# A change to a kernel

A Trainium2 kernel in raw Bass. Each change is traced through the code before it is run; then its result is given, and at the end why.

## The inputs

From the reference program:

~~~python
D_MODEL = 1024
BATCH = 1
SEQ = 512
DEPTH = 2
DEC_BATCH = 1
DEC_SEQ = 64
PAST_LEN = 1024
CHUNK = 64
MIX = D_MODEL
A_HEADS = 8
A_KV_HEADS = 2
A_HEAD_DIM = (MIX // 2) // A_HEADS
WINDOW = 128
WINDOW_CHUNKS = WINDOW // CHUNK
ROPE_THETA = 500000.0
ROPE_DIM = A_HEAD_DIM // 4
M_HEADS = 4
M_HEAD_DIM = (MIX // 2) // M_HEADS
D_FF = 4 * D_MODEL
NORM_EPS = 1e-6
NEG = -1e30
A_Q = A_HEADS * A_HEAD_DIM
A_KV = A_KV_HEADS * A_HEAD_DIM
M_W = M_HEADS * M_HEAD_DIM
IN_COLS = A_Q + 2 * A_KV + 4 * M_W + 2 * M_HEADS
kernel_name = 'hymba_mlstm_swa_sink_streaming_step'
_drawn_inputs = setup_inputs
def setup_inputs(seed: int = 0) -> dict:
    key = jax.random.key(seed)
    ks = jax.random.split(key, 20)
    f32 = jnp.float32
    nrm = lambda k, s: jax.random.normal(k, s, dtype=f32)
    gate_b = jnp.concatenate([
        0.1 * nrm(ks[9], (DEPTH, M_HEADS)),
        jnp.linspace(3.0, 6.0, M_HEADS, dtype=f32)[None, :] + 0.1 * nrm(ks[10], (DEPTH, M_HEADS))], axis=-1)
    return {
        'x_prompt': nrm(ks[0], (BATCH, SEQ, D_MODEL)),
        'x_sample': nrm(ks[1], (DEC_BATCH, DEC_SEQ, D_MODEL)),
        'cache_k': nrm(ks[2], (DEPTH, DEC_BATCH, WINDOW, A_KV_HEADS, A_HEAD_DIM)),
        'cache_v': nrm(ks[3], (DEPTH, DEC_BATCH, WINDOW, A_KV_HEADS, A_HEAD_DIM)),
        'state_C': 0.1 * nrm(ks[4], (DEPTH, DEC_BATCH, M_HEADS, M_HEAD_DIM, M_HEAD_DIM)),
        'state_n': 0.1 * nrm(ks[5], (DEPTH, DEC_BATCH, M_HEADS, M_HEAD_DIM)),
        'state_m': 0.5 * nrm(ks[6], (DEPTH, DEC_BATCH, M_HEADS)),
        'norm1_g': 1.0 + 0.02 * nrm(ks[7], (DEPTH, D_MODEL)),
        'w_in': nrm(ks[8], (DEPTH, D_MODEL, IN_COLS)) * D_MODEL ** -0.5,
        'gate_b': gate_b,
        'attn_sink': 0.5 * nrm(ks[11], (DEPTH, A_HEADS)),
        'mnorm_g': 1.0 + 0.02 * nrm(ks[12], (DEPTH, M_W)),
        'w_out': nrm(ks[13], (DEPTH, MIX, D_MODEL)) * MIX ** -0.5,
        'norm2_g': 1.0 + 0.02 * nrm(ks[14], (DEPTH, D_MODEL)),
        'w_up': nrm(ks[15], (DEPTH, D_MODEL, D_FF)) * D_MODEL ** -0.5,
        'w_down': nrm(ks[16], (DEPTH, D_FF, D_MODEL)) * D_FF ** -0.5,
        'final_g': 1.0 + 0.02 * nrm(ks[17], (D_MODEL,)),
    }
def setup_inputs(seed=0):
    import zlib
    import numpy as np
    out = dict(_drawn_inputs(seed))
    spreads = {}
    factors = {'attn_sink': 8.0, 'mnorm_g': 5.29, 'final_g': 8.245, 'norm2_g': 2.972}
    for name, (base, spread) in spreads.items():
        noise = np.random.default_rng([zlib.crc32(name.encode()), seed]).standard_normal(out[name].shape)
        drawn = base * np.exp(spread * noise) if base else spread * noise
        out[name] = __import__('jax').numpy.asarray(drawn.astype(out[name].dtype))
    for name, factor in factors.items():
        out[name] = (out[name] * factor).astype(out[name].dtype)
    return out
~~~

## The kernel

This version passes the check below. Parts that the changes do not touch are left out, as marked.

~~~python
from contextlib import ExitStack
import concourse.bass as bass
from concourse import mybir
F32 = mybir.dt.float32
F32R = mybir.dt.float32r
ALU = mybir.AluOpType
ACT = mybir.ActivationFunctionType
AX = mybir.AxisListType
P = 128
DM = 1024
KT = DM // P
SEQ, DEC = 512, 64
T = SEQ + DEC
HALF = T // 2
DEPTH = 2
L = 64
# ... lines 17 to 19 left out
WIN = 128
AH, AG, AD = 8, 2, 64
# ... lines 22 to 29 left out
FF = 4 * DM
GROUPS = FF // DM
EPS = 1e-6
A_SCALE = float(AD) ** -0.5
K_SCALE = float(MD) ** -0.5
ROPE_DIM = AD // 4
# ... lines 36 to 42 left out
S_MLP = 31
SLOTS = S_MLP + GROUPS * KT
TILES = SLOTS + 8
# ... lines 46 to 51 left out
def constants():
# ... lines 53 to 56 left out
    half = ROPE_DIM // 2
# ... lines 58 to 82 left out
def hymba_step(nc, inputs, outs):
    (x_prompt, x_sample, cache_k, cache_v, state_C, state_n, state_m, norm1_g, w_in, gate_b,
     attn_sink, mnorm_g, w_out, norm2_g, w_up, w_down, final_g, const) = inputs
    (y_prompt, y_sample, p_k, p_v, p_C, p_n, p_m, s_k, s_v, s_C, s_n, s_m) = outs
    with ExitStack() as ctx:
        def sem(name):
            return ctx.enter_context(nc.semaphore(name))
# ... lines 90 to 101 left out
        xg = place("xg", [P, KT, T], where=top[0])
# ... lines 103 to 105 left out
        hid_h = place("hid_h", [P, KT, T], F32R)
        hl_off = top[0]
        hid_l = place("hid_l", [P, KT, T], F32R)
# ... lines 109 to 121 left out
        rms = place("rms", [P, T])
        ssum = place("ssum", [P, T])
        tmp_off = top[0]
        tmp = [place(f"tmp{i}", [P, T]) for i in range(3)]
        sqr = tmp[2]
        stage = place("stage", [P, 2, KT * 2 * P])
        w_hi = place("w_hi", [P, 2, KT * P], F32R)
        w_lo = place("w_lo", [P, 2, KT * P], F32R)
# ... lines 130 to 132 left out
        ident, ones = io[:, 0:P], io[:, P:2 * P]
# ... lines 134 to 137 left out
        last_sq = place("last_sq", [P, T], where=xl_off)
# ... lines 139 to 172 left out
        eps_col = small[:, 0:1]
        sink_c = [small[:, 8 + AJ * l:8 + AJ * (l + 1)] for l in range(DEPTH)]
        nsink_c = [small[:, 16 + AJ * l:16 + AJ * (l + 1)] for l in range(DEPTH)]
        bi_c = [small[0:MH, 24 + l:25 + l] for l in range(DEPTH)]
        ms_c = [small[0:MH, 26 + l:27 + l] for l in range(DEPTH)]
        bf_c = [small[32:32 + MH, 24 + l:25 + l] for l in range(DEPTH)]
        att_s = small[:, 32:64]
        def gain(n, k):
            r = 2 * DEPTH if n == 2 * DEPTH else n // 2 + (DEPTH if n % 2 else 0)
            return gains[:, r * KT + k:r * KT + k + 1]
        psum = ctx.enter_context(nc.psum_tensor("psum", [P, 8, 512], F32))
        acc = [psum[:, 2 * i:2 * i + 2, 0:HALF] for i in range(2)]
# ... lines 185 to 191 left out
        s_hi, s_lo = sem("s_hi"), sem("s_lo")
        s_gz = sem("s_gz")
        s_tile = sem("s_tile")
        s_evac = sem("s_evac")
# ... lines 196 to 201 left out
        s_r0 = sem("s_r0")
        s_sum, s_ss, s_rms = sem("s_sum"), sem("s_ss"), sem("s_rms")
# ... lines 204 to 221 left out
        s_dn = sem("s_dn")
        s_tv, s_vev, s_tk, s_kev, s_wv = sem("s_tv"), sem("s_vev"), sem("s_tk"), sem("s_kev"), sem("s_wv")
        s_e, s_ex, s_swp, s_sw, s_nd = sem("s_e"), sem("s_ex"), sem("s_swp"), sem("s_sw"), sem("s_nd")
        s_bc, s_qw, s_nq, s_nm = sem("s_bc"), sem("s_qw"), sem("s_nq"), sem("s_nm")
        s_dsq, s_hsq, s_em, s_mx = sem("s_dsq"), sem("s_hsq"), sem("s_em"), sem("s_mx")
        s_nu, s_nn, s_u, s_st = sem("s_nu"), sem("s_nn"), sem("s_u"), sem("s_st")
        s_ssm, s_s2, s_rs, s_hm, s_hmh, s_hmd = (sem("s_ssm"), sem("s_s2"), sem("s_rs"), sem("s_hm"), sem("s_hmh"),
# ... lines 229 to 234 stand in the diff
            return s if s < S_WOA else (S_WOA + 2 * (s - S_WOA) if s < S_MLP else s + 8)
        def end_tile(g):
            return TILES * (g // SLOTS) + tile_of(g % SLOTS + 1)
        landed, got = {}, [0, 0]
        for n in range(PAIRS * DEPTH):
            got[n % 2] += 16 * {2: 4, 3: 4, 12: 2, 13: 2}.get(n % PAIRS, 1)
            landed[n] = got[n % 2]
        fills = {}
        def plan_fills(kind, first, end, steps, counts, at_last):
            u = first
            for c in range(steps):
                for i, n in enumerate(at_last if c == steps - 1 else counts):
# ... lines 247 to 271 left out
        def x_ready(n, k):
# ... lines 273 to 275 left out
            return s_evac, TILES * l + (S_WOA + 8 if second else TILES - 8) + k + 1
# ... lines 277 to 284 left out
        def pair_cols(p):
            return slice(p * P, p * P + rows(p))
# ... lines 287 to 301 left out
        def _(sp):
            sp.dma_start(io[:], const[:, C_ID:C_ID + 2 * P]).then_inc(s_const, 16)
            zf = z[:, :, :].rearrange("p a t -> p (a t)")
            sp.dma_start(zf[0:DEC, 4 * DM:5 * DM], x_sample[0]).then_inc(s_xsin, 16)
            xp = zf[:, 0:4 * DM].rearrange("p (t c) -> p t c", t=4)
            def load_x(q):
                rows2, cols = slice(q % 2 * 2, q % 2 * 2 + 2), slice(q // 2 * 512, (q // 2 + 1) * 512)
                sp.dma_start(xp[:, rows2, cols], x_prompt[0, q % 2 * 2 * P:(q % 2 + 1) * 2 * P, cols].rearrange(
# ... lines 310 to 312 left out
            sp.wait_ge(s_xsin, 16)
            for l in range(DEPTH):
                for p in range(S_MLP // 2 + 1):
                    n = PAIRS * l + p
                    if p >= 2:
                        sp.wait_ge(s_lo, SLOTS * l + 2 * (p - 2) + 1)
                    elif l:
                        sp.wait_ge(s_lo, SLOTS * l - 2 + 2 * p)
                    dst = stage[:, n % 2, :]
                    if p == 0:
                        sp.dma_start(dst[:, 0:KT * P].rearrange("p (k c) -> p k c", k=KT),
# ... lines 324 to 327 left out
                    elif p in (2, 3):
                        d5 = dst.rearrange("p (k q g c) -> p k q g c", k=KT, q=2, g=AG)
                        for q in range(2):
                            for g in range(AG):
                                col = g * AJ * AD + (2 * (p - 2) + q) * AD
                                sp.dma_start(d5[:, :, q, g, :], w_in[l, :, col:col + AD].rearrange(
                                    "(k p) c -> p k c", p=P)).then_inc(s_ld[n % 2], 16)
                    elif p < 12:
                        col = COL_K if p == 1 else (COL_MK, COL_MQ, COL_MO, COL_MV)[(p - 4) // 2] + (p % 2) * 2 * P
                        sp.dma_start(dst.rearrange("p (k c) -> p k c", k=KT),
                                     w_in[l, :, col:col + 2 * P].rearrange("(k p) c -> p k c", p=P)).then_inc(s_ld[n % 2], 16)
                        if n == 1:
                            sp.dma_start(rstage[:], const[:, C_R:C_R + R_COLS]).then_inc(s_rc, 16)
                    else:
                        cols = slice((p % 2) * 4 * P, (p % 2 + 1) * 4 * P)
                        d3 = dst.rearrange("p (k c) -> p k c", k=AJ)
                        if p < 14:
                            for g in range(AG):
                                sp.dma_start(d3[g * AD:(g + 1) * AD], w_out[l, g * AJ * AD:(g + 1) * AJ * AD, cols].rearrange(
                                    "(j p) c -> p j c", p=AD)).then_inc(s_ld[n % 2], 16)
                        else:
                            sp.dma_start(d3, w_out[l, AQ:, cols].rearrange("(k p) c -> p k c", p=P)).then_inc(s_ld[n % 2], 16)
                slot_m = SLOTS * l + S_MLP
                with sp.Fori(0, GROUPS) as g:
                    for pi in range(4):
                        if pi < 2:
                            sp.wait_ge(s_lo, slot_m - 2 + 8 * g + 2 * pi)
                        else:
                            sp.wait_ge(s_uw, 4 * (UP * l + 4 * g + pi - 2) + 4)
                        sp.dma_start(raw_of(pi), w_up[l, :, bass.ds(g * DM + pi * 2 * P, 2 * P)].rearrange(
                            "(k p) c -> p k c", p=P)).then_inc(s_ld[pi % 2], 16)
                    for d in range(4):
                        if d < 2:
                            sp.wait_ge(s_uw, 4 * (UP * l + 4 * g + d + 2) + 4)
                        else:
# ... lines 363 to 372 stand in the diff
            chain = [0]
            def link(ins):
                chain[0] += 1
                ins.then_inc(s_pool, 1)
                pool.wait_ge(s_pool, chain[0])
            def squares(n):
                if n:
                    pool.wait_ge(s_ss, n)
                tiles = (KT if n < 2 * DEPTH else KT - 1) if n else 3
                for k in range(tiles):
                    pool.wait_ge(*x_ready(n, k))
                    if k == 0:
                        link(nc.gpsimd.tensor_tensor(ssum[:], x[:, k, :], x[:, k, :], ALU.mult))
                    else:
                        link(nc.gpsimd.tensor_tensor(sqr[:], x[:, k, :], x[:, k, :], ALU.mult))
                        last = nc.gpsimd.tensor_tensor(ssum[:], ssum[:], sqr[:], ALU.add)
                        if k < tiles - 1:
                            link(last)
                last.then_inc(s_sum, 1)
            squares(0)
            for l in range(DEPTH):
                for p in range(NP):
# ... lines 395 to 400 left out
                    nc.gpsimd.tensor_tensor(wsv[0:r, :, 0:MD], vtok[0:r], w.to_broadcast([r, MH, MD]), ALU.mult).then_inc(s_wv, 1)
                    if p:
                        pool.wait_ge(s_nq, (NP - 1) * l + p)
                        nc.gpsimd.tensor_tensor(nq[0:r, :, 0:r], nq[0:r, :, 0:r], sw[0:r, :, 0:r], ALU.add).then_inc(s_dn, 1)
                squares(2 * l + 2)
        @block.scalar
        def _(act):
            chain = [0]
            def link(ins):
                chain[0] += 1
                ins.then_inc(s_act, 1)
                act.wait_ge(s_act, chain[0])
            A = nc.scalar.activation
            zf = z[:, :, :].rearrange("p a t -> p (a t)")
            def split(g):
                if g >= SLOTS * DEPTH:
                    return
                l, s = g // SLOTS, g % SLOTS
                n = PAIRS * l + (s + 1) // 2
                act.wait_ge(s_ld[n % 2], landed[n])
                if g >= 2:
                    act.wait_ge(s_tile, end_tile(g - 2))
                if s == 0:
                    act.wait_ge(s_gz, 2)
                    A(w_hi[:, g % 2, :].rearrange("p (k a b) -> p k a b", k=KT, b=32)[:, :, 0:2, 0:MH],
                      gate_raw(n), ACT.Copy).then_inc(s_hi, 1)
                    return
                k = KT if s < S_WOA or s >= S_MLP else 4
                A(w_hi[:, g % 2, :].rearrange("p (k c) -> p k c", k=k),
                  stage[:, n % 2, :].rearrange("p (k q c) -> p k q c", k=k, q=2)[:, :, (s + 1) % 2, :],
                  ACT.Copy).then_inc(s_hi, 1)
            def norm_tile(n, k):
                act.wait_ge(*x_ready(n, k))
                A(xh[:, k, :], x[:, k, :], ACT.Copy, scale=gain(n, k)).then_inc(s_xh, 1)
            def whole_tile(n, k):
                A(xn[k // 4][:, k % 4, :], x[:, k, :], ACT.Copy, scale=gain(n, k)).then_inc(s_xn, 1)
            def round_sums(l, n, b, lo=0, hi=4):
                act.wait_ge(s_tf, 7 * l + n)
                if b == 1:
                    A(th[:, b, lo:hi, :], t2f[:, lo:hi, :], ACT.Copy, scale=-1.0).then_inc(s_th, 1)
                else:
                    A(th[:, b, lo:hi, :], tf[:, b, lo:hi, :], ACT.Copy).then_inc(s_th, 1)
            def rms_of(n):
                act.wait_ge(s_ss, n + 1)
# ... lines 445 to 447 left out
                A(two(tmp[0][:]), psum[:, 4:6, 0:HALF], ACT.Identity, bias=eps_col, scale=1.0 / DM).then_inc(s_r0, 1)
# ... lines 449 to 457 left out
            with nc.allow_non_contiguous_dma(reason="a few bytes"):
                act.dma_start(small[0:MH, 24:24 + DEPTH], gate_b[:, 0:MH].rearrange("l h -> h l")).then_inc(s_sml, 16)
                act.dma_start(small[32:32 + MH, 24:24 + DEPTH], gate_b[:, MH:].rearrange("l h -> h l")).then_inc(s_sml, 16)
                act.dma_start(small[0:MH, 26:26 + DEPTH], state_m.rearrange("l b h -> (b h) l")).then_inc(s_sml, 16)
            def copy_x(k):
                act.wait_ge(s_xT, 2 + k)
                A(x[:, k, 0:SEQ], psum[:, k, :], ACT.Copy).then_inc(s_x0a, 1)
# ... lines 465 to 476 left out
            for k in range(3, KT):
                A(z[:, 2 + k - 3, :], x[:, k, :], ACT.Square).then_inc(s_sqa, 1)
            act.wait_ge(s_rc, 16)
            A(rconst[:], rstage[:], ACT.Copy).then_inc(s_rcon, 1)
            for l in range(DEPTH):
# ... lines 482 to 501 left out
                A(row(3, 1), row(2, 1), ACT.Ln, bias=1.0).then_inc(s_g1, 1)
# ... lines 503 to 509 left out
                A(vwin[:, 4:8, :], psum[:, 6, :].rearrange("p (n c) -> p n c", n=4), ACT.Copy).then_inc(s_seta, 1)
# ... lines 511 to 513 left out
                act.dma_start(s_k[l, 0].rearrange("t g d -> t (g d)"), kout[0:DEC, 1, :]).then_inc(s_kvo, 16)
                act.dma_start(p_v[l, 0].rearrange("t g d -> t (g d)"), vwin[:, SAMPLE - 2, :]).then_inc(s_kvo, 16)
                act.dma_start(s_v[l, 0].rearrange("t g d -> t (g d)"), vwin[0:DEC, SAMPLE, :]).then_inc(s_kvo, 16)
                def fill(kind, c, i):
                    for s in slots_done(kind, c, i):
                        split(g0 + s + 2)
                        if S_MO <= s < S_MV:
                            act.wait_ge(s_evac, TILES * l + s + 1)
                            A(z[:, 12 + s - S_MO, :], z[:, 12 + s - S_MO, :], ACT.Exp, scale=-1.0).then_inc(s_moe, 1)
                fill("s", 0, 0)
                for c in range(NC):
# ... lines 525 to 528 left out
                    for j in range(AJ):
                        A(prob[:, j, 0:nk], psum[:, 4 + j // 2, (j % 2) * (WIN + L):(j % 2) * (WIN + L) + nk], ACT.Exp,
                          bias=att_s[:, 4 + j:5 + j], scale=A_SCALE, accum_out=att_s[:, 8 + j:9 + j])
                    act.wait_ge(s_sn, a + 1)
                    A(att_s[:, 16:16 + AJ], att_s[:, 12:12 + AJ], ACT.Exp).then_inc(s_p, 1)
# ... lines 534 to 555 left out
                def scores_exp(p):
                    r = rows(p)
                    act.wait_ge(s_e, NP * l + p + 1)
                    A(eexp[0:r, :, 0:r], ch(5, p)[0:r], ACT.Exp).then_inc(s_ex, 1)
                def token_major(p, dst, arrived, done):
                    r = rows(p)
                    act.wait_ge(arrived, NP * l + p + 1)
                    A(dst[0:r], psum[0:r, 7, :].rearrange("p (h d) -> p h d", h=MH), ACT.Copy).then_inc(done, 1)
                def finish(p):
                    act.wait_ge(s_hm, NP * l + p + 1)
                    A(hid_h[:, MH:2 * MH, pair_cols(p)], tt(tmp[2], p), ACT.Copy).then_inc(s_hmh, 1)
# ... lines 567 to 573 left out
                for p in range(NP):
# ... lines 575 to 580 left out
                    A(hsq[:, :, 0:r], ch(6, p), ACT.Square).then_inc(s_hsq, 1)
                    act.wait_ge(s_nd, a + 1)
                    A(dsq[:, :, 0:r], ch(4, p), ACT.Square, scale=EPS ** 0.5).then_inc(s_dsq, 1)
# ... lines 584 to 591 left out
                    A(tt(tmp[1], p), rstd[:, :, 0:r], ACT.Square, scale=0.5 ** 0.5).then_inc(s_rs, 1)
# ... lines 593 to 604 left out
                def up_hi_raw(g, pi):
                    act.wait_ge(*up_loaded(l, g, pi))
                    A(w_tile(w_hi, slot_m), raw_of(pi)[:, :, 0:P], ACT.Copy).then_inc(s_uh, 1)
                def up_hi_s21(u, n=3):
                    act.wait_ge(s_su, 4 * u + n)
                    A(w_tile(w_hi, slot_m + 1), s21[:].rearrange("p a k c -> p (a k) c"), ACT.Copy).then_inc(s_uh, 1)
                def up_hi_s34(u):
                    act.wait_ge(s_su, 4 * u + 4)
                    A(xh[:, 0:4, HALF:HALF + 2 * P], s34[:], ACT.Copy).then_inc(s_uh, 1)
                def up_hi_a22(pi):
                    A(w6_h[:], raw_of(pi)[:, 4:8, P:2 * P], ACT.Copy).then_inc(s_uh, 1)
                def down_hi(g, i):
                    act.wait_ge(*down_loaded(l, g, i))
                    A(w_tile(w_hi, slot_m + i), tile_raw(i), ACT.Copy).then_inc(s_hi, 1)
                def even_tile(u, pi):
# ... lines 620 to 622 left out
                    A(mix[:, 0, :], mix[:, 0, :], ACT.Square).then_inc(s_ev, 1)
                    act.wait_ge(s_ev, 2 * u + 2)
                    A(hid_h[:, 2 * pi, :], mix[:, 0, :], ACT.Copy).then_inc(s_hidh, 1)
                def odd_tile(u, pi):
                    act.wait_ge(s_c22, u + 2)
                    act.wait_ge(s_pr, 7 * u + 7)
                    A(mix[:, 1, 0:HALF], psum[:, 6 + pi % 2, 0:HALF], ACT.Relu, scale=-1.0).then_inc(s_fa, 1)
                    A(mix[:, 1, HALF:T], mix[:, 1, HALF:T], ACT.Relu, scale=-1.0).then_inc(s_od, 1)
                    act.wait_ge(s_fa, u + 3)
                    act.wait_ge(s_od, 2 * u + 1)
                    A(mix[:, 1, :], mix[:, 1, :], ACT.Square).then_inc(s_od, 1)
                    act.wait_ge(s_od, 2 * u + 2)
                    A(hid_h[:, 2 * pi + 1, :], mix[:, 1, :], ACT.Copy).then_inc(s_hidh, 1)
                def plain_hi(i):
                    act.wait_ge(*up_loaded(l, 0, 0))
                    A(w_tile(w_hi, slot_m + i), tile_raw(i), ACT.Copy).then_inc(s_uh, 2)
                def plain_relu(i, free):
                    A(two(mix[:, i, :]), acc[(tile_m + i) % 2], ACT.Relu).then_inc(free, 1)
                def plain_rest(i, free, step):
                    u = UP * l
                    act.wait_ge(free, u + 3)
                    A(mix[:, i, :], mix[:, i, :], ACT.Square).then_inc(step, 2)
                    act.wait_ge(step, 2 * u + 2)
                    A(hid_h[:, i, :], mix[:, i, :], ACT.Copy).then_inc(s_hidh, 1)
                def first_pair():
# ... lines 648 to 660 left out
                    A(small[:, 5:6], eps_col, ACT.Copy).then_inc(s_snap, 4)
                    act.wait_ge(s_pr, 7 * u + 7)
                    up_hi_s21(u + 1, 4)
                def squares(k):
                    if k >= 3:
                        act.wait_ge(s_sa, 6 * l + k - 2)
                    A((ssum, rms, sqr)[0 if k == 0 else 1 + k % 2][:], x[:, k, :], ACT.Square).then_inc(s_sq, 1)
                def group(g, first=False, last=False):
                    if first:
                        first_pair()
                    for pi in range(int(first), 4):
                        u = UP * l + 4 * g + pi
                        bank_a = psum[:, 6 + pi % 2, 0:HALF]
                        act.wait_ge(s_pr, 7 * u + 1)
                        act.wait_ge(s_fd, u + 2)
                        A(snap[:, 0, :], bank_a, ACT.Copy).then_inc(s_snap, 1)
# ... lines 677 to 689 left out
                        A(snap[:, 1, :], bank_a, ACT.Copy).then_inc(s_snap, 1)
                        act.wait_ge(s_pr, 7 * u + 4)
                        act.wait_ge(s_c22, u + 1)
                        A(snap[:, 2, :], psum[:, bank_c + pi % 2, 0:HALF], ACT.Copy).then_inc(s_snap, 1)
# ... lines 694 to 699 left out
                        if first:
                            for k in range(*((3, 3), (3, 5), (5, KT))[pi - 1]):
                                squares(k)
                        act.wait_ge(s_pr, 7 * u + 5)
                        A(snap[:, 3, :], bank_a, ACT.Copy).then_inc(s_snap, 1)
                        if first or pi < 3:
                            act.wait_ge(s_pr, 7 * u + 6)
                        if first and pi < 3:
                            up_hi_s21(u + 1, 4)
                        elif pi < 3:
                            up_hi_s34(u + 1)
                        elif first:
                            down_hi(g, 1)
                        even_tile(u, pi)
                    odd_tile(UP * l + 4 * g + 3, 3)
# ... lines 715 to 721 stand in the diff
                        elif last:
                            split(g0 + SLOTS + i - 6)
                        elif i == 6:
                            up_hi_raw(g + 1, 0)
                        else:
                            up_hi_s21(UP * l + 4 * g + 4)
                            up_hi_s34(UP * l + 4 * g + 4)
                        if last and l < DEPTH - 1:
                            norm_tile(2 * l + 2, i)
                        elif last:
                            act.wait_ge(*x_ready(2 * DEPTH, i))
                            A(xg[:, i, :], x[:, i, :], ACT.Copy, scale=gain(2 * DEPTH, i)).then_inc(s_xg, 1)
# ... lines 734 to 741 left out
                act.wait_ge(s_tile, end_tile(slot_m - 2))
# ... lines 743 to 750 left out
                act.wait_ge(s_tile, end_tile(slot_m - 1))
                plain_hi(1)
                norm_tile(n, 7)
                whole_tile(n, 7)
                round_sums(l, 5, 1, 2, 4)
                group(0, first=True)
                with act.Fori(1, GROUPS - 1) as g:
# ... lines 758 to 778 stand in the diff
        def _(dve):
            chain = [0]
            def link(ins):
                chain[0] += 1
                ins.then_inc(s_dve, 1)
                dve.wait_ge(s_dve, chain[0])
            V = nc.vector
            f = lambda ap: ap.bitcast(F32)
            def split(g):
                if g >= SLOTS * DEPTH:
                    return
                l, s = g // SLOTS, g % SLOTS
# ... lines 791 to 795 left out
                else:
                    k = KT if s < S_WOA or s >= S_MLP else 4
                    pick = lambda w: w[:, g % 2, :].rearrange("p (k c) -> p k c", k=k)
                    src = stage[:, n % 2, :].rearrange("p (k q c) -> p k q c", k=k, q=2)[:, :, (s + 1) % 2, :]
                V.tensor_tensor(pick(w_lo), src, f(pick(w_hi)), ALU.subtract).then_inc(s_lo, 1)
            def norm_tile(n, k):
                dve.wait_ge(s_xh, KT * n + k + 1)
                V.scalar_tensor_tensor(xl[:, k, :], x[:, k, :], gain(n, k), f(xh[:, k, :]),
                                       ALU.mult, ALU.subtract).then_inc(s_xl, 1)
            def rms_of(n):
                dve.wait_ge(s_r0, n + 1)
                link(V.scalar_tensor_tensor(tmp[1][:], tmp[1][:], -1.0, tmp[0][:], ALU.mult, ALU.mult))
                last = V.scalar_tensor_tensor(rms[:], tmp[1][:], 1.5, rms[:], ALU.add, ALU.mult)
                if n % 2:
                    link(last)
                    last = V.tensor_tensor(rms[:], rms[:], rms[:], ALU.mult)
                last.then_inc(s_rms, 1)
                dve.wait_ge(s_rms, n + 1)
            V.memset(eps_col, EPS).then_inc(s_gain, 1)
# ... lines 815 to 818 left out
            V.memset(f(w_hi[:, 0, :]), 0.0).then_inc(s_gz, 1)
            V.memset(f(w_lo[:, 0, :]), 0.0).then_inc(s_gz, 1)
# ... lines 821 to 823 left out
            V.tensor_copy(x[:, :, SEQ:T], psum[:, 7, :].rearrange("p (k t) -> p k t", k=KT)).then_inc(s_xs, 1)
            def copy_x(k):
                dve.wait_ge(s_xT, 2 + k)
                V.tensor_copy(x[:, k, 0:SEQ], psum[:, k, :]).then_inc(s_x0, 1)
# ... lines 828 to 853 left out
            def rotary(l, s, out):
                t = TILES * l + tile_of(s)
                src = acc[t % 2]
                dve.wait_ge(s_tile, t + 1)
# ... lines 858 to 864 left out
                V.tensor_tensor(two(tmp[1][:]), src, two(z[:, 0, :]), ALU.mult).then_inc(s_evac, 1)
                link(V.tensor_tensor(tmp[0][:], tmp[0][:], z[:, 1, :], ALU.mult))
                dve.wait_ge(s_evac, t + 1)
                V.tensor_tensor(out, tmp[0][:], tmp[1][:], ALU.add).then_inc(s_rot, 1)
            for l in range(DEPTH):
                g0, t0 = SLOTS * l, TILES * l
                def plain(s, out, scale=None):
                    t = t0 + tile_of(s)
                    dve.wait_ge(s_tile, t + 1)
                    if scale is None:
                        return V.tensor_tensor(two(out), acc[t % 2], two(rms[:]), ALU.mult).then_inc(s_evac, 1)
                    return V.scalar_tensor_tensor(two(out), acc[t % 2], scale, two(rms[:]), ALU.mult, ALU.mult).then_inc(s_evac, 1)
                def add_x(t, m):
                    dve.wait_ge(s_tile, t + 1)
                    V.tensor_tensor(two(x[:, m, :]), two(x[:, m, :]), acc[t % 2], ALU.add).then_inc(s_evac, 1)
                split(g0 + 2)
                rms_of(2 * l)
                dve.wait_ge(s_tile, t0 + 1)
                a0 = acc[t0 % 2]
                V.tensor_tensor(two(row(0)), a0[0:MH], two(rms[0:MH, :]), ALU.mult)
                V.tensor_tensor(two(row(1, 1)), a0[32:32 + MH], two(rms[32:32 + MH, :]), ALU.mult).then_inc(s_evac, 1)
# ... lines 886 to 1060 left out
                for p in range(NP):
# ... lines 1062 to 1075 left out
                    V.scalar_tensor_tensor(m2, ch(6, p), 1.0 / MD, dsq[:, :, 0:r], ALU.mult, ALU.add).then_inc(s_s2, 1)
# ... lines 1077 to 1082 left out
                    V.tensor_tensor(hm, z[:, 4:8, pair_cols(p)], rs, ALU.mult).then_inc(s_hm, 1)
# ... lines 1084 to 1097 left out
                def up_lo_s21(u, n=2):
                    dve.wait_ge(s_uh, 4 * u + n)
                    V.tensor_tensor(w_tile(w_lo, slot_m + 1), s21[:].rearrange("p a k c -> p (a k) c"),
                                    f(w_tile(w_hi, slot_m + 1)), ALU.subtract).then_inc(s_uw, 1)
# ... lines 1102 to 1108 left out
                def up_sums(g, pi, v, swapped=False):
# ... lines 1110 to 1117 left out
                    V.tensor_tensor(s1, a21, a22, ALU.add).then_inc(s_su, 1)
                    V.tensor_tensor(s3, a11, a21, ALU.add).then_inc(s_su, 1)
                    dve.wait_ge(s_su, 4 * u + 1)
                    V.tensor_tensor(s2, s1, a11, ALU.add).then_inc(s_su, 1)
                    dve.wait_ge(s_su, 4 * u + 3)
                    V.tensor_tensor(s4, s2, a12, ALU.add).then_inc(s_su, 1)
                def down_lo(g, i):
                    dve.wait_ge(s_hi, slot_m + 8 * g + i + 1)
                    V.tensor_tensor(w_tile(w_lo, slot_m + i), tile_raw(i), f(w_tile(w_hi, slot_m + i)),
                                    ALU.subtract).then_inc(s_lo, 1)
                def hid_low(g, k):
                    dve.wait_ge(s_hidh, hid0 + 8 * g + k + 1)
                    V.tensor_tensor(hid_l[:, k, :], mix[:, k % 2, :], f(hid_h[:, k, :]), ALU.subtract).then_inc(s_hid, 1)
                def add_square(k):
# ... lines 1132 to 1134 left out
                    V.tensor_tensor(ssum[:], ssum[:], (rms, sqr)[k % 2][:], ALU.add).then_inc(s_sum if k == KT - 1 else s_sa, 1)
                def sum_rounded(b, n, lo=0, hi=4):
                    dve.wait_ge(s_th, 5 * l + n)
                    if b == 1:
                        V.scalar_tensor_tensor(tl[:, b, lo:hi, :], t2f[:, lo:hi, :], -1.0, f(th[:, b, lo:hi, :]),
                                               ALU.mult, ALU.subtract).then_inc(s_tl, 1)
                    else:
                        V.tensor_tensor(tl[:, b, lo:hi, :], tf[:, b, lo:hi, :], f(th[:, b, lo:hi, :]), ALU.subtract).then_inc(s_tl, 1)
# ... lines 1143 to 1146 left out
                def first_pair():
# ... lines 1148 to 1151 left out
                    V.tensor_tensor(tf[:, 2], xn[1][:, :, HALF:T], xn[0][:, :, HALF:T], ALU.subtract).then_inc(s_tf, 1)
                    V.tensor_tensor(tf[:, 3], t2f, xn[1][:, :, 0:HALF], ALU.subtract).then_inc(s_tf, 1)
# ... lines 1154 to 1164 left out
                def group(g, first=False, last=False):
                    if first:
                        first_pair()
                    for pi in range(int(first), 4):
# ... lines 1169 to 1181 left out
                        else:
                            dve.wait_ge(s_evac, tile_m + 8 * g)
                        V.tensor_tensor(mix[:, 0, 0:HALF], psum[:, bank_d + pi % 2, 0:HALF], snap[:, 0, :], ALU.add).then_inc(s_fd, 1)
# ... lines 1185 to 1202 left out
                        V.tensor_tensor(mix[:, 1, HALF:T], snap[:, 3, :], snap[:, 2, :], ALU.add).then_inc(s_c22, 1)
                        dve.wait_ge(s_pr, 7 * u + 6)
                        V.tensor_tensor(mix[:, 0, HALF:T], psum[:, bank_c + pi % 2, 0:HALF], snap[:, 1, :], ALU.add).then_inc(s_fc, 1)
                        if first and pi < 3:
                            up_lo_s21(u + 1, 3)
                            add_square(2 * pi - 1)
                            add_square(2 * pi)
                        elif pi < 3:
                            up_lo_s34(u + 1)
                        elif first:
                            down_lo(g, 1)
                    hid_low(g, 6)
# ... lines 1215 to 1221 stand in the diff
                            dve.wait_ge(s_evac, t)
                        else:
                            dve.wait_ge(s_hid, hid0 + 8 * g + 8)
                        V.tensor_tensor(two(tmp[0][:]), acc[(tile_m + i) % 2], two(rms[:]), ALU.mult).then_inc(s_dm, 1)
                        dve.wait_ge(s_dm, 8 * GROUPS * l + 8 * g + i + 1)
                        V.tensor_tensor(x[:, i, :], x[:, i, :], tmp[0][:], ALU.add).then_inc(s_evac, 1)
                        if i < 6:
                            down_lo(g, i + 2)
                        elif last:
                            split(g0 + SLOTS + i - 6)
# ... lines 1232 to 1236 left out
                        if i == 5 and not last:
                            up_sums(g + 1, 0, None)
                        if last and l < DEPTH - 1:
# ... lines 1240 to 1242 left out
                def second_sum(k):
                    V.scalar_tensor_tensor(t2f[:, k, :], x[:, 4 + k, HALF:T], gain(n, 4 + k), tf[:, 0, k, :],
                                           ALU.mult, ALU.add).then_inc(s_tf, 1)
# ... lines 1246 to 1257 left out
                V.tensor_tensor(tf[:, 0], xn[0][:, :, 0:HALF], xn[0][:, :, HALF:T], ALU.subtract).then_inc(s_tf, 1)
# ... lines 1259 to 1261 left out
                dve.wait_ge(s_evac, t0 + tile_of(S_WOM) + 6)
# ... lines 1263 to 1268 left out
                dve.wait_ge(s_evac, t0 + tile_of(S_WOM) + 7)
                second_sum(2)
                sum_rounded(1, 2, 0, 2)
                norm_tile(n, 6)
                add_wom(7)
                dve.wait_ge(s_evac, t0 + tile_of(S_WOM) + 8)
                second_sum(3)
                norm_tile(n, 7)
                group(0, first=True)
# ... lines 1278 to 1295 stand in the diff
            TR = nc.tensor.transpose
            zf = z[:, :, :].rearrange("p a t -> p (a t)")
            def products(t, lhs, k, first, last, hi_mov, lo_mov):
                ins = None
                for n, (w, mov) in enumerate(((w_hi, hi_mov), (w_hi, lo_mov), (w_lo, hi_mov))):
                    for a in range(2):
                        ins = M(acc[t % 2][:, a, :], lhs(w), mov[:, k, a * HALF:(a + 1) * HALF],
                                start=first and n == 0, stop=last and n == 2)
                return ins
            def sum_squares(n):
                pe.wait_ge(s_sum, n + 1)
# ... lines 1307 to 1310 left out
                parts = [ssum[:]] if n else [ssum[:], z[:, 2, :]]
                for a in range(2):
                    for i, part in enumerate(parts):
                        ins = M(psum[:, 4 + a, 0:HALF], ones, part[:, a * HALF:(a + 1) * HALF], start=i == 0,
                                stop=i == len(parts) - 1)
                ins.then_inc(s_ss, 1)
            def unit(l, u):
                s, e = u // 8, u % 8
                g = SLOTS * l + s
                if e == 0:
                    pe.wait_ge(s_lo, g + 1)
                    if s == S_WOA:
                        pe.wait_ge(s_ao, NC * (l + 1))
                if s < S_WOA:
                    t, k, first, last = TILES * l + s, e, e == 0, e == 7
# ... lines 1326 to 1328 left out
                    mov = (xh, xl)
                    kk = k
                else:
                    m, k = e // 4, e % 4
                    t, first, last = TILES * l + tile_of(s) + m, k == 0, k == 3
                    lhs = lambda w: w[:, g % 2, k * 2 * P + m * P:k * 2 * P + (m + 1) * P]
                    mov = (hid_h, hid_l)
                    kk = k + (4 if s >= S_WOM else 0)
                if first and t >= 2:
                    pe.wait_ge(s_evac, t - 1)
                ins = products(t, lhs, kk, first, last, *mov)
                if last:
                    ins.then_inc(s_tile, 1)
            def wom_first(l):
                g, t = SLOTS * l + S_WOM, TILES * l + tile_of(S_WOM)
                pe.wait_ge(s_lo, g + 1)
                pe.wait_ge(s_evac, t - 1)
                for a in range(2):
                    pe.wait_ge(s_hmd, NP * (l + 1) if a else NP * l + -(-HALF // P))
# ... lines 1348 to 1352 left out
                ins.then_inc(s_tile, 1)
# ... lines 1354 to 1361 left out
            def turn_x(half):
                for t in range(4):
                    if t % 2 == 0:
                        pe.wait_ge(s_xin[2 * half + t // 2], 16)
# ... lines 1366 to 1374 left out
            TR(psum[:, 6, 0:56], zf[0:56, 5 * DM:5 * DM + P], ident[0:56, 0:56]).then_inc(s_gnT, 1)
            pe.wait_ge(s_x0, 1)
            pe.wait_ge(s_x0a, 1)
            for l in range(DEPTH):
# ... lines 1379 to 1392 left out
                pe.wait_ge(s_evac, TILES * l + S_AV + 1)
                pe.wait_ge(s_cl, 16 * 3 * (l + 1))
                pe.wait_ge(s_rms, 2 * l + 1)
# ... lines 1396 to 1407 left out
                for c in range(NC):
                    a, nk = NC * l + c, keys(c)
                    for j in range(AJ):
                        for g in range(AG):
                            d, at = slice(g * AD, (g + 1) * AD), (j // 2) * (WIN + L)
# ... lines 1413 to 1450 left out
                    if c == 4:
# ... lines 1452 to 1455 left out
                        M(psum[:, 7, 64:64 + NP * MH], ones[0:MH, :], g9[0:MH, 48:48 + NP * MH], start=True, stop=True).then_inc(s_gt, 1)
# ... lines 1457 to 1480 left out
                pe.wait_ge(s_evac, TILES * l + S_MO)
# ... lines 1482 to 1487 left out
                pe.wait_ge(s_evac, TILES * l + S_WOA)
# ... lines 1489 to 1491 left out
                for p in range(NP):
# ... lines 1493 to 1508 left out
                    M(psum[:, 4, 0:MD + 1], ktok[0:r, MH - 1], wsv[0:r, MH - 1], start=True, stop=True).then_inc(s_nu, 1)
# ... lines 1510 to 1533 left out
                    M(psum[:, 6, 0:MH * r].rearrange("p (h t) -> p h t", h=MH), ones, hsq[:, :, 0:r], start=True, stop=True).then_inc(s_ssm, 1)
# ... lines 1535 to 1551 left out
                def up_pair(g, pi, first=False, swapped=False):
# ... lines 1553 to 1575 left out
                    if pi < 2:
                        pe.wait_ge(s_evac, tile_m + 8 * g - 1)
# ... lines 1578 to 1584 left out
                    if pi < 2:
                        pe.wait_ge(s_evac, tile_m + 8 * g)
# ... lines 1587 to 1601 left out
                def down_tile(g, i):
                    pe.wait_ge(s_lo, slot_m + 8 * g + i + 1)
                    if i >= 2:
                        pe.wait_ge(s_evac, tile_m + 8 * g + i - 1)
                    elif i:
                        pe.wait_ge(s_fc, UP * l + 4 * g + 6)
                    else:
                        pe.wait_ge(s_fd, UP * l + 4 * g + 6)
                    for k in range(KT):
                        if i == 0:
                            pe.wait_ge(s_hid, hid0 + 8 * g + k + 1)
                        lhs = lambda w: w[:, (slot_m + i) % 2, k * P:(k + 1) * P]
                        ins = products(tile_m + i, lhs, k, k == 0, k == KT - 1, hid_h, hid_l)
                    ins.then_inc(s_tile, 1)
                def plain_pair():
                    u = UP * l
                    for i in range(2):
                        pe.wait_ge(s_uw, 4 * u + 2 * i + 2)
                        pe.wait_ge(s_evac, tile_m - 1 + i)
# ... lines 1621 to 1623 left out
                            lhs = lambda w: w[:, (slot_m + i) % 2, k * P:(k + 1) * P]
                            ins = products(tile_m + i, lhs, k, k == 0, k == KT - 1, xh, xl)
                            if i == 1 and k == 3:
                                ins.then_inc(s_pr, 1)
                        ins.then_inc(s_pr, 3)
                plain_pair()
                for pi in range(1, 4):
                    up_pair(0, pi, pi == 1, True)
# ... lines 1632 to 1676 stand in the diff
        "attn_sink", "mnorm_g", "w_out", "norm2_g", "w_up", "w_down", "final_g"]
_OUTS = [(1, SEQ, DM), (1, DEC, DM)] + [(DEPTH, 1, WIN, AG, AD)] * 2 + [
    (DEPTH, 1, MH, MD, MD), (DEPTH, 1, MH, MD), (DEPTH, 1, MH)] + [(DEPTH, 1, DEC, AG, AD)] * 2 + [
    (DEPTH, 1, MH, MD, MD), (DEPTH, 1, MH, MD), (DEPTH, 1, MH)]
def kernel(**inputs):
    import numpy as _np
    import concourse.bacc as _bacc
    from concourse.bass_utils import run_bass_kernel_spmd as _run
# ... lines 1685 to 1687 left out
    ins = [nc.dram_tensor(name, a.shape, F32, kind="ExternalInput").ap() for name, a in arrays.items()]
    outs = [nc.dram_tensor(f"out_{i}", shape, F32, kind="ExternalOutput").ap() for i, shape in enumerate(_OUTS)]
# ... lines 1690 to 1692 left out
~~~

## The check

Each version is built for the chip and then run in the instruction-level simulator with its race detector on. The run must end, and the outputs must be finite and agree with the reference within bounds. A version can fail by a data race, a semaphore race, a deadlock, NaN or inf, wrong values, a read of memory that it has not written, or a refusal by the build. The simulator fills memory that was never written with NaN and refuses most reads of bytes that still belong to an earlier tile.

## Change 1, to the kernel above

~~~diff
--- before.py
+++ after.py
@@ -229,6 +229,7 @@
                                                  sem("s_hmd"))
         s_ct, s_co = sem("s_ct"), sem("s_co")
         s_lsq = sem("s_lsq")
+        s_lhalf, s_lx, s_xgh = sem("s_lhalf"), sem("s_lx"), sem("s_xgh")
         s_xg, s_yt, s_yed, s_yea = sem("s_xg"), sem("s_yt"), sem("s_yed"), sem("s_yea")
         s_kvo, s_mo, s_cno, s_yo = sem("s_kvo"), sem("s_mo"), sem("s_cno"), sem("s_yo")
         def tile_of(s):
@@ -363,10 +364,13 @@
                             sp.wait_ge(s_lo, slot_m + 8 * g + 2 * (d - 2) + 2)
                         sp.dma_start(raw_of(d), w_down[l, bass.ds(g * DM, DM), bass.ds(d * 2 * P, 2 * P)].rearrange(
                             "(k p) c -> p k c", p=P)).then_inc(s_ld[d % 2], 16)
-            for t in range(4):
+            for t in range(3):
                 sp.wait_ge(s_yed, t + 1)
                 sp.wait_ge(s_yea, t + 1)
                 sp.dma_start(y_prompt[0, t * P:(t + 1) * P, :], zf[:, t * DM:(t + 1) * DM]).then_inc(s_yo, 16)
+            sp.wait_ge(s_yed, 4)
+            sp.wait_ge(s_yea, 4)
+            sp.dma_start(y_sample[0], zf[0:DEC, 4 * DM:5 * DM]).then_inc(s_yo, 16)
             sp.wait_ge(s_yo, 5 * 16)
         @block.gpsimd
         def _(pool):
@@ -715,7 +719,7 @@
                     if first:
                         act.wait_ge(s_hid, 8 * GROUPS * l + 8)
                         rms_of(2 * l + 1)
-                    for i in range(KT):
+                    for i in range(KT - 1 if last and l == DEPTH - 1 else KT):
                         act.wait_ge(s_tile, tile_m + 8 * g + i + 1)
                         if i < 6:
                             down_hi(g, i + 2)
@@ -758,21 +762,39 @@
                     group(g)
                 group(GROUPS - 1, last=True)
                 act.wait_ge(s_uw, 4 * UP * (l + 1))
-            act.wait_ge(s_ss, 2 * DEPTH + 1)
-            sums = psum[:, 1, 0:5]
-            link(A(att_s[:, 0:5], sums, ACT.Ln, bias=eps_col, scale=1.0 / DM))
-            link(A(att_s[:, 0:5], att_s[:, 0:5], ACT.Exp, scale=-0.5))
-            A(att_s[:, 5:10], att_s[:, 0:5], ACT.Square, scale=0.5 ** 0.5)
-            A(att_s[:, 10:15], sums, ACT.Identity, bias=eps_col, scale=1.0 / DM).then_inc(s_r0, 1)
+            def last_gained(half):
+                cols = slice(half * HALF, (half + 1) * HALF)
+                A(xg[:, KT - 1, cols], x[:, KT - 1, cols], ACT.Copy, scale=gain(2 * DEPTH, KT - 1)).then_inc(s_xgh, 1)
+            def last_factor(half):
+                lo, hi = ((0, 2), (2, 5))[half]
+                part = lambda at: att_s[:, at + lo:at + hi]
+                act.wait_ge(s_ss, 2 * DEPTH + 1 + half)
+                sums = psum[:, 1, lo:hi]
+                link(A(part(0), sums, ACT.Ln, bias=eps_col, scale=1.0 / DM))
+                link(A(part(0), part(0), ACT.Exp, scale=-0.5))
+                A(part(5), part(0), ACT.Square, scale=0.5 ** 0.5)
+                A(part(10), sums, ACT.Identity, bias=eps_col, scale=1.0 / DM).then_inc(s_r0, 1)
+            def last_columns(t, n, bank):
+                m = P if t < 4 else DEC
+                act.wait_ge(s_yt, n)
+                A(zf[0:m, t * DM + 512:(t + 1) * DM], psum[0:m, bank, :], ACT.Copy,
+                  scale=att_s[0:m, t:t + 1]).then_inc(s_yea, 1)
+            act.wait_ge(s_lx, 1)
+            last_gained(0)
+            last_factor(0)
+            act.wait_ge(s_evac, TILES * DEPTH)
+            last_gained(1)
             act.wait_ge(s_rms, 2 * DEPTH + 1)
-            for t in range(5):
-                m = P if t < 4 else DEC
-                act.wait_ge(s_yt, (5, 6, 7, 8, 10)[t])
-                A(zf[0:m, t * DM + 512:(t + 1) * DM], psum[0:m, (0, 2, 3, 1, 0)[t], :], ACT.Copy,
-                  scale=att_s[0:m, t:t + 1]).then_inc(s_yea, 1)
+            last_columns(0, 3, 0)
+            last_factor(1)
+            last_columns(1, 4, 2)
+            act.wait_ge(s_rms, 2 * DEPTH + 2)
+            last_columns(2, 6, 3)
+            last_columns(4, 8, 0)
+            last_columns(3, 10, 1)
             act.wait_ge(s_yed, 5)
             act.wait_ge(s_yea, 5)
-            act.dma_start(y_sample[0], zf[0:DEC, 4 * DM:5 * DM]).then_inc(s_yo, 16)
+            act.dma_start(y_prompt[0, 3 * P:4 * P, :], zf[:, 3 * DM:4 * DM]).then_inc(s_yo, 16)
             act.wait_ge(s_cno, 16 * 4 * DEPTH)
             act.wait_ge(s_kvo, 16 * 6 * DEPTH)
         @block.vector
@@ -1215,7 +1237,7 @@
                     hid_low(g, 7)
                     if first:
                         rms_of(2 * l + 1)
-                    for i in range(KT):
+                    for i in range(KT - 1 if last and l == DEPTH - 1 else KT):
                         t = tile_m + 8 * g + i
                         dve.wait_ge(s_tile, t + 1)
                         if i:
@@ -1278,18 +1300,40 @@
                 with dve.Fori(1, GROUPS - 1) as g:
                     group(g)
                 group(GROUPS - 1, last=True)
-            dve.wait_ge(s_evac, TILES * DEPTH)
-            V.tensor_tensor(last_sq[:], x[:, KT - 1, :], x[:, KT - 1, :], ALU.mult).then_inc(s_lsq, 1)
-            dve.wait_ge(s_r0, 2 * DEPTH + 1)
-            link(V.scalar_tensor_tensor(att_s[:, 5:10], att_s[:, 5:10], -1.0, att_s[:, 10:15], ALU.mult, ALU.mult))
-            V.scalar_tensor_tensor(att_s[:, 0:5], att_s[:, 5:10], 1.5, att_s[:, 0:5], ALU.add, ALU.mult).then_inc(s_rms, 1)
-            dve.wait_ge(s_rms, 2 * DEPTH + 1)
+            def last_half(half):
+                cols = slice(half * HALF, (half + 1) * HALF)
+                last_x = x[:, KT - 1, cols]
+                if half:
+                    dve.wait_ge(s_tile, TILES * DEPTH)
+                else:
+                    dve.wait_ge(s_lhalf, 1)
+                    dve.wait_ge(s_evac, TILES * DEPTH - 1)
+                link(V.tensor_tensor(tmp[0][:, cols], psum[:, 2 + half, 0:HALF], rms[:, cols], ALU.mult))
+                V.tensor_tensor(last_x, last_x, tmp[0][:, cols], ALU.add).then_inc((s_lx, s_evac)[half], 1)
+                dve.wait_ge(*((s_lx, 1), (s_evac, TILES * DEPTH))[half])
+                V.tensor_tensor(last_sq[:, cols], last_x, last_x, ALU.mult).then_inc(s_lsq, 1)
+            def last_factor(half):
+                lo, hi = ((0, 2), (2, 5))[half]
+                part = lambda at: att_s[:, at + lo:at + hi]
+                dve.wait_ge(s_r0, 2 * DEPTH + 1 + half)
+                link(V.scalar_tensor_tensor(part(5), part(5), -1.0, part(10), ALU.mult, ALU.mult))
+                V.scalar_tensor_tensor(part(0), part(5), 1.5, part(0), ALU.add, ALU.mult).then_inc(s_rms, 1)
+                dve.wait_ge(s_rms, 2 * DEPTH + 1 + half)
             zf = z[:, :, :].rearrange("p a t -> p (a t)")
-            for t in range(5):
+            def last_columns(t, n, bank):
                 m = P if t < 4 else DEC
-                dve.wait_ge(s_yt, (1, 2, 3, 4, 9)[t])
-                V.tensor_scalar(zf[0:m, t * DM:t * DM + 512], psum[0:m, 4 + t % 4, :], att_s[0:m, t:t + 1], None,
+                dve.wait_ge(s_yt, n)
+                V.tensor_scalar(zf[0:m, t * DM:t * DM + 512], psum[0:m, bank, :], att_s[0:m, t:t + 1], None,
                                 ALU.mult).then_inc(s_yed, 1)
+            last_half(0)
+            last_half(1)
+            last_factor(0)
+            last_columns(0, 1, 4)
+            last_columns(1, 2, 5)
+            last_factor(1)
+            last_columns(2, 5, 6)
+            last_columns(4, 7, 4)
+            last_columns(3, 9, 7)
         @block.tensor
         def _(pe):
             M = nc.tensor.matmul
@@ -1632,45 +1676,71 @@
                 sum_squares(2 * l + 1)
                 for i in range(KT):
                     down_tile(0, i)
-                with pe.Fori(1, GROUPS) as g:
+                with pe.Fori(1, GROUPS if l < DEPTH - 1 else GROUPS - 1) as g:
                     for pi in range(4):
                         up_pair(g, pi)
                     for i in range(KT):
                         down_tile(g, i)
+                if l == DEPTH - 1:
+                    for pi in range(4):
+                        up_pair(GROUPS - 1, pi)
+                    for i in range(KT - 1):
+                        down_tile(GROUPS - 1, i)
             def turn(t, half, bank):
                 m = P if t < 4 else DEC
                 for k in range(4):
                     ins = TR(psum[0:m, bank, k * P:(k + 1) * P], xg[:, half * 4 + k, t * P:t * P + m], ident)
                 ins.then_inc(s_yt, 1)
-            def add_sums(squares, first):
-                for t in range(4):
-                    M(psum[:, 1, t:t + 1], squares[:, t * P:(t + 1) * P], ones[:, 0:1], start=first and t == 0, stop=not first,
-                      skip_group_check=True)
+            def column_sum(squares, t, first, last):
+                if t < 4:
+                    return M(psum[:, 1, t:t + 1], squares[:, t * P:(t + 1) * P], ones[:, 0:1], start=first, stop=last,
+                             skip_group_check=True)
                 for q in range(2):
-                    ins = M(psum[q * DEC:(q + 1) * DEC, 1, 4:5], squares[:, SEQ:T], ones[:, 0:1], start=False, stop=not first,
+                    ins = M(psum[q * DEC:(q + 1) * DEC, 1, 4:5], squares[:, SEQ:T], ones[:, 0:1], start=False, stop=last,
                             skip_group_check=True)
                 return ins
-            pe.wait_ge(s_sum, 2 * DEPTH + 1)
-            pe.wait_ge(s_evac, TILES * DEPTH - 1)
-            add_sums(ssum, True)
-            pe.wait_ge(s_xg, 4)
+            def last_tile():
+                t = TILES * DEPTH - 1
+                pe.wait_ge(s_lo, SLOTS * (DEPTH - 1) + S_MLP + 8 * GROUPS)
+                pe.wait_ge(s_evac, t - 1)
+                for a in range(2):
+                    cols = slice(a * HALF, (a + 1) * HALF)
+                    for k in range(KT):
+                        if a == 1 and k == 6:
+                            pe.wait_ge(s_sum, 2 * DEPTH + 1)
+                            pe.wait_ge(s_evac, t)
+                            for c in range(5):
+                                column_sum(ssum, c, c == 0, False)
+                            pe.wait_ge(s_lsq, 1)
+                            for c in range(2):
+                                ins = column_sum(last_sq, c, False, True)
+                            ins.then_inc(s_ss, 1)
+                        for n, (w, mov) in enumerate(((w_hi, hid_h), (w_hi, hid_l), (w_lo, hid_h))):
+                            ins = M(acc[1][:, a, :], w[:, (SLOTS * (DEPTH - 1) + S_MLP + 7) % 2, k * P:(k + 1) * P], mov[:, k, cols],
+                                    start=k == 0 and n == 0, stop=k == KT - 1 and n == 2)
+                    ins.then_inc((s_lhalf, s_tile)[a], 1)
+            last_tile()
+            pe.wait_ge(s_xg, KT - 1)
             turn(0, 0, 4)
             turn(1, 0, 5)
-            pe.wait_ge(s_lsq, 1)
-            add_sums(last_sq, False).then_inc(s_ss, 1)
-            turn(2, 0, 6)
-            turn(3, 0, 7)
-            pe.wait_ge(s_xg, KT)
-            pe.wait_ge(s_evac, TILES * DEPTH)
+            pe.wait_ge(s_xgh, 1)
             turn(0, 1, 0)
             turn(1, 1, 2)
+            pe.wait_ge(s_r0, 2 * DEPTH + 1)
+            pe.wait_ge(s_lsq, 2)
+            for c in range(2, 5):
+                ins = column_sum(last_sq, c, False, True)
+            ins.then_inc(s_ss, 1)
+            turn(2, 0, 6)
+            pe.wait_ge(s_xgh, 2)
             turn(2, 1, 3)
-            pe.wait_ge(s_r0, 2 * DEPTH + 1)
-            turn(3, 1, 1)
             pe.wait_ge(s_yed, 1)
             turn(4, 0, 4)
             pe.wait_ge(s_yea, 1)
             turn(4, 1, 0)
+            turn(3, 0, 7)
+            pe.wait_ge(s_r0, 2 * DEPTH + 2)
+            turn(3, 1, 1)
 def norm_rows(g):
     return g.rearrange("l (k p) -> (l k) p", p=P)
 _INS = ["x_prompt", "x_sample", "cache_k", "cache_v", "state_C", "state_n", "state_m", "norm1_g", "w_in", "gate_b",
~~~

### Trace

1. Inventory, in diff order.
 - Three semaphores are added: `s_lhalf`, `s_lx`, `s_xgh`.
 - SP stores prompt blocks 0..2, then `y_sample`.
 - ACT's last group runs i=0..6 in the last layer. Its tail becomes `last_gained`, `last_factor`, `last_columns` by halves, and it stores prompt block 3.
 - DVE's last group also runs i=0..6. Its tail becomes `last_half(0/1)`, `last_factor`, `last_columns`.
 - PE in the last layer loops g=1..2, unrolls group 3 with 7 down tiles, then runs `last_tile`, `column_sum` and reordered `turn` calls. Banks 0..7 are touched.

2. Constants. HALF=288, SLOTS=31+32=63, TILES=71, TILES*DEPTH=142. In layer 1 slot_m=94. x_ready's `TILES - 8` gives tile_m=71+63-24=110, because the eight tiles of group 3 are 134..141. Does `last_tile` address the same things as `down_tile(3, 7)`?
 - Its t is 141, which is odd, so acc[1] covers banks 2 and 3.
 - The weight slot is (63+31+7)%2=1, equal to (94+7)%2.
 - The s_lo wait is 63+31+32=126, equal to slot_m+24+8.
 - The s_evac wait is 140, equal to tile_m+24+7-1. It covers tile 139, the previous user of acc[1].
 - hid_h and hid_l were waited on per k in tile i=0 on the same PE queue. All operands match.

3. PE loop split. Layer 0 keeps g=1..3. Layer 1 runs g=1,2, then four up pairs with g=3 and tiles i=0..6. No down tile is lost or doubled. The int argument is a form already used by `up_pair(0, ...)`. The body of `up_pair` is partly left out.

4. Accumulation inside `last_tile`. For a=0, 24 matmuls go to bank 2 and the last raises s_lhalf. For a=1, bank 3 starts at k=0 and pauses at k=6 for sums in bank 1. Can the start in bank 1 disturb bank 3? The Trainium skill's PSUM page says a starting matmul clears bits only in the 2 KiB bank of its output, over the quadrants written. Banks 2 and 3 are unaffected. In bank 1 only c=0 starts, over 128 partitions; columns 1..4 find clear bits and overwrite. The later last_sq matmuls have start=False and add.

5. Is bank 1 free at that point? It last held the second half of tile 140. `pe.wait_ge(s_evac, t)` with t=141 covers its evacuation. ssum is ready at s_sum 5: Pool's squares(0), (2), (4) plus the two DVE-side sums. Pool's last call uses seven tiles, up to s_evac 135+6=141, so it does not need the last tile.

6. Could k=6 deadlock? PE waits for s_lsq 1 there. DVE's `last_half(0)` needs s_lhalf 1 (raised already) and s_evac 141 (raised at i=6). It reads bank 2 while PE is in bank 3, links the product, adds to x[:,7,0:288], raises s_lx, waits for it, and squares into last_sq[:,0:288]. Nothing there needs s_tile 142, so the cycle does not exist. Columns c=0,1 read last_sq 0..255, inside 0..287.

7. Second half. s_tile reaches 142 at the end of `last_tile`. DVE then reads bank 3, raises s_evac to 142 and s_lsq to 2. tmp[0] halves are disjoint and the earlier reader finished under s_evac 141. Pool uses ssum and tmp[2], never tmp[0].

8. As a guess, last_sq lies on xl and xg at an earlier place offset; the lines around it are left out. Is the earlier write of last_sq safe against xl readers? The readers printed are PE products, which precede the s_lhalf matmul; matmuls complete in program order.

9. Gained tile. ACT writes xg[:,7,0:288] after s_lx 1 and xg[:,7,288:576] after s_evac 142. turn(0,1) reads columns 0..127 and turn(1,1) 128..255, both after s_xgh 1. turn(2,1) reads 256..383, crossing the seam, and follows `pe.wait_ge(s_xgh, 2)`. turn(4) and turn(3) come later. `s_xg` now ends at 7 and PE waits for `KT - 1`=7.

10. Factor columns. Half 0 uses att_s 0:2, 5:7, 10:12; half 1 uses 2:5, 7:10, 12:15. They are disjoint. s_ss goes 4→5→6, s_r0 4→5→6, s_rms 4→5→6, and waits use 2*DEPTH+1 and +2. The Ln is linked and the Identity raises s_r0 on ACT's FIFO queue, so both reads of bank 1 are behind it. PE's second writes to bank 1, columns 2..4, follow s_r0 5, so no bank 1 collision with ACT's first reading.

11. turn order on s_yt: (0,0,b4)=1, (1,0,b5)=2, (0,1,b0)=3, (1,1,b2)=4, (2,0,b6)=5, (2,1,b3)=6, (4,0,b4)=7, (4,1,b0)=8, (3,0,b7)=9, (3,1,b1)=10. DVE asks 1/b4, 2/b5, 5/b6, 7/b4, 9/b7 for t=0,1,2,4,3. ACT asks 3/b0, 4/b2, 6/b3, 8/b0, 10/b1. All ten agree.

12. Bank reuse.
 - b0: s_evac 141 precedes it.
 - b2: s_xgh 1 follows s_lx, after DVE's linked read.
 - b3: s_xgh 2 follows s_evac 142.
 - b4 again: s_yed 1. b0 again: s_yea 1.
 - b1: s_r0 6 follows ACT's reads of columns 2:5.
 - b4..b7 at first: ACT's earlier reads of them are behind s_xg 7.

13. Tail cycle check. PE's s_r0 5 needs only s_ss 5. PE then raises s_ss 6 before waiting for s_xgh 2, s_yed 1, s_yea 1. ACT reaches s_xgh 2 after s_evac 142, then s_rms 5 from DVE, column 0 (s_yea 1), then s_ss 6, s_r0 6. DVE needs s_r0 5, s_yt 1 and 2, then s_r0 6. ACT's s_rms 6 follows. Every wait has its source earlier; no loop.

14. Stores. DVE and ACT both count t=0,1,2,4,3. SP's t=0..2 wait for counts 1..3 and y_sample for 4, which is t=4. ACT stores block 3 after 5 and 5. s_yo gets four increments from SP and one from ACT, total 80, the only value awaited. zf is written after all PE products, since s_yt follows them in order.

15. s_dm ends one lower, but only the deleted i=7 used its final value. The removed ACT i=7 also held a split call, which returns at once for g>=126. Three more semaphores are not shown to exceed what the kernel may allocate; the full count is not printed.

16. Weighing. The riskiest new access is DVE's reading of bank 2 while PE still works on tile 141, closed by `s_lhalf` on the last a=0 matmul and separate banks. Next is the reuse of bank 1, closed by the s_r0 waits. No fault was found in the printed lines; the forecast is a pass, with left-out overlays as the residual risk.

Verdict before the run: it passes the check (chance of passing: 88 in 100).

### Result

The version passed the check. It also gave the right result on a Trainium2 chip.

## Why change 1 passed

A near version failed with a data race:

~~~text
PsumBankConflict: PSUM bank conflict (core 0): PE WRITE(psum) and the earlier Activation READ(psum) both use PSUM bank 1, partitions 0-31, and nothing orders them: the earlier instruction is Activation instruction #993 and engine PE is only synchronized with Activation instructions through #989.
Prior Instruction I-2734 : ACT Activation out=[dt.float32@small_85_set+42:[[64, 128], [1, 2]]] in=[dt.float32@psum_set+512:[[4096, 128], [1, 2]], dt.float32@small_85_set:[[64, 128], [1, 1]], 0.0009765625, 0] func=ActivationFunctionType.Identity  update:S[s_r0]++1
[cut]
~~~

From that version to this one:

~~~diff
--- before.py
+++ after.py
@@ -1727,4 +1727,5 @@
             turn(0, 1, 0)
             turn(1, 1, 2)
+            pe.wait_ge(s_r0, 2 * DEPTH + 1)
             pe.wait_ge(s_lsq, 2)
             for c in range(2, 5):
~~~

The weak point is PSUM bank 1. In `last_factor(0)` the Scalar engine reads columns 0 and 1 there, through `Ln` and then `Identity`. The Tensor engine later writes columns 2 to 4 of the same bank with `column_sum(last_sq, c, False, True)`. Disjoint columns do not help: the Trainium skill's PSUM page says two engines may not use one bank and quadrant at once, whatever the address. `pe.wait_ge(s_r0, 2 * DEPTH + 1)`, a wait for 5, orders them, because the half-0 `Identity` is the instruction that raises `s_r0` to 5.

The near version lacked only that line. Its message names the pair: a PE write and instruction #993, the `Identity` that reads two columns at `psum_set+512` into `small_85_set+42`, which is `att_s[:, 10:12]`. The last waits left before the write were `s_xgh` 1 and `s_lsq` 2. The first is raised by `last_gained(0)`, before the reads, and is likely #989. The second comes from the Vector engine, and its printed waits do not depend on those reads.

The trace in hindsight. The forecast was right. Step 10 decided it: "PE's second writes to bank 1, columns 2..4, follow s_r0 5", the order that the near version lacks. Step 16 ranks bank 2 first and bank 1 next, though the near run fails on bank 1. The recounted numbers hold: tile 141, weight slot 1, `s_lo` 126, `s_evac` 140 and 141, ten `s_yt` values, `s_yo` 80. Step 8 rested on left-out placement lines, and "last_sq lies on xl and xg" is a guess as to `xg`. Step 12 on banks 4 to 7, step 3 on `up_pair` and step 15 on the semaphore total also rested on unprinted lines. The pass settles these for the simulator, and the chip gave the right result in its run.

To carry over. When a change splits a PSUM read and a later matmul write into parts that share one bank, check that the writer has a wait from which it follows that the last earlier read of that bank is complete, even where the columns are disjoint.
